# A change to a kernel

A Trainium2 kernel in raw Bass. Each change is traced through the code before it is run; then its result is given, and at the end why.

## The inputs

From the reference program:

~~~python
D_MODEL = 1024
BATCH = 1
SEQ = 512
DEPTH = 2
CHUNK = 64
MEM_LEN = 256
N_A_LAYERS = DEPTH // 2
N_B_LAYERS = DEPTH - N_A_LAYERS
MEM_HEADS = 4
MEM_HEAD_DIM = 64
MEM_W = MEM_HEADS * MEM_HEAD_DIM
MAIN_W = D_MODEL - MEM_W
CONV_W = MAIN_W
CONV_K = 3
DIFF_HEAD_DIM = 64
DIFF_HEADS = MAIN_W // (2 * DIFF_HEAD_DIM)
DIFF_QK = DIFF_HEADS * DIFF_HEAD_DIM
ROPE_DIM = DIFF_HEAD_DIM // 4
ROPE_THETA = 500000.0
D_FF = 4 * D_MODEL
Q_BLOCK = 128
EPS = 1e-6
SUBLN_EPS = 1e-5
DEPTH_2 = 1
D_MIX = D_MODEL
CONV_CH = D_MIX // 2
CONV_GROUPS = 8
CONV_WIDTH = 31
SB_HEADS = 8
SB_HEAD_DIM = 64
SB_WIDTH = SB_HEADS * SB_HEAD_DIM
D_FF_2 = int(math.ceil((8 * D_MODEL / 3) / 256) * 256)
IN_COLS = 2 * CONV_CH + 3 * SB_WIDTH
_drawn_inputs = setup_inputs
def setup_inputs(seed=0):
    out = dict(first_inputs(seed))
    for name, value in second_inputs(seed + 1).items():
        if name != "x":
            out[name + "_2"] = value
    return out
def setup_inputs(seed=0):
    import zlib
    import numpy as np
    out = dict(_drawn_inputs(seed))
    spreads = {}
    factors = {'norm_mlp': 3.811,
     'b_q_norm': 8.0,
     'b_subln': 45.368,
     'kv_norm': 5.144,
     'k_norm': 8.0,
     'mem_norm': 8.0,
     'mem_q_norm': 8.0,
     'mem_k_norm': 8.0,
     'conv_b_2': 22.424,
     'conv_ln_g_2': 117.511,
     'conv_ln_b_2': 200.0,
     'g_pre_mix_2': 8.0,
     'attn_norm_g_2': 64.0,
     'g_post_mix_2': 31.494,
     'g_pre_ffn_2': 24.734,
     'g_post_ffn_2': 34.996}
    for name, (base, spread) in spreads.items():
        noise = np.random.default_rng([zlib.crc32(name.encode()), seed]).standard_normal(out[name].shape)
        drawn = base * np.exp(spread * noise) if base else spread * noise
        out[name] = __import__('jax').numpy.asarray(drawn.astype(out[name].dtype))
    for name, factor in factors.items():
        out[name] = (out[name] * factor).astype(out[name].dtype)
    return out
~~~

## The kernel

This version passes the check below. Parts that the changes do not touch are left out, as marked.

~~~python
import itertools
import math
import numpy as np
import concourse.bass as bass
from concourse import mybir
ALU = mybir.AluOpType
ACT = mybir.ActivationFunctionType
AX = mybir.AxisListType
F32 = mybir.dt.float32
F32R = mybir.dt.float32r
BF16 = mybir.dt.bfloat16
T = 512
D = 1024
# ... lines 14 to 19 left out
NEG = -1e30
# ... lines 21 to 48 left out
def constants():
# ... lines 50 to 54 left out
    chunk = np.where(i[None, :] // 64 <= i[:, None] // 64, 0.0, NEG).astype(np.float32)
# ... lines 56 to 64 left out
    def wait_ge(self, sem, value):
        if value > self.met.get(sem.name, 0):
            self.e.wait_ge(sem, value)
            self.met[sem.name] = value
class Chunk:
    def __init__(self, first, ks, n, tiles, at):
        self.first, self.ks, self.n, self.tiles, self.at = first, ks, n, tiles, at
        self.kts = [len(k) for k in ks]
        self.last = first + len(ks) - 1
def build(nc, cols, ins, out):
    sems = {}
    def S(name):
        if name not in sems:
            sems[name] = nc.alloc_semaphore(f"s_{name}")
        return sems[name]
# ... lines 80 to 92 left out
    banks = [nc.alloc_psum_tensor(f"ps{b}", [128, 512], F32) for b in range(8)]
    X = sb([128, 4, D])
    Ah, Al = sb([128, 8, T], F32R), sb([128, 8, T], F32R)
    a_off, b_off = top[0] - 32768, top[0]
    Bh, Bl = sb([128, 8, T], F32R), sb([128, 8, T], F32R)
# ... lines 98 to 108 left out
    FS = sb([128, 16])
# ... lines 110 to 118 left out
        def take(shape, dt=F32):
            t = place(shape, dt, at[0])
            at[0] += size(shape, dt)
            assert at[0] <= 229344, at[0]
            return t
        take.at = at
        return take
    r_end = 229344 - 4096
    SQ = place([128, D], F32, r_end)
# ... lines 128 to 130 left out
    SL, CH = {}, {}
    n_at = [0]
    def slab(parts, r0, kt, gain=None):
        src, at = [], 0
        for w, c0, n in parts:
            src.append((w[r0:r0 + kt * 128, c0:c0 + n].rearrange("(k p) c -> p k c", p=128), at, n))
            at += n
        slabs.append((src, kt, at, gain, r0 // 128))
        return len(slabs) - 1
    def chunk(parts, ks, tiles=4, gain=None):
        first = len(slabs)
        for k in ks:
            slab(parts, 128 * k[0], len(k), gain)
        c = Chunk(first, ks, sum(p[2] for p in parts), tiles, n_at[0])
        n_at[0] += tiles - 1
        return c
    def by(per, rows=8):
        return [list(range(k, min(k + per, rows))) for k in range(0, rows, per)]
    W = ins
    for l in range(2):
        CH["mem", l] = chunk([(W["w_mem_kv"][l], 0, 512)], by(2), tiles=2)
    CH["qm"] = chunk([(W["a_w_in"][0], 2304, 256)], by(4))
    for j in range(6):
        for c, c0 in enumerate((768, 1536, 0)):
            SL["gate", 3 * j + c] = slab([(W["a_w_in"][0], c0 + j * 128, 128)], 0, 8)
    for l in range(2):
        if l == 0:
            for n in range(2):
                CH["wo", 0, n] = chunk([(W["w_o"][0], 512 * n, 512)], by(2))
        else:
            wq, wkv, wo = W["b_w_q"][0], W["w_kv"], W["w_o"][1]
            CH["qb"] = chunk([(wq, 256, 128), (wq, 640, 384)], by(2), gain="mix1")
            CH["kb"] = chunk([(wkv, 256, 128), (wkv, 640, 128), (wkv, 1280, 256)], by(2), gain="kv")
            CH["qa"] = chunk([(wq, 0, 256), (wq, 384, 256)], by(2), gain="mix1")
            CH["ka"] = chunk([(wkv, 0, 256), (wkv, 384, 256)], by(2), gain="kv")
            CH["va"] = chunk([(wkv, 768, 512)], by(2), gain="kv")
            CH["o1", 0] = chunk([(wo, 0, 512)], [[6, 7], [4, 5]])
            CH["o1", 1] = chunk([(wo, 512, 512)], [[6, 7], [4, 5], [0, 1]])
            CH["o2", 0] = chunk([(wo, 0, 512)], [[0, 1], [2, 3]])
            CH["o2", 1] = chunk([(wo, 512, 512)], [[2, 3]])
        for g in range(4):
            for m in range(8):
                SL["up", l, 8 * g + m] = slab([(W["w_up"][l], (8 * g + m) * 128, 128)], 0, 8)
            for n in range(2):
                CH["down", l, g, n] = chunk([(W["w_down"][l][1024 * g:1024 * g + 1024, :], 512 * n, 512)], by(2))
    w2 = W["w_in_2"][0]
    IN_FIRST = ["g0", "v0", "g3", "v3", "g1", "v1", "g2", "v2", "q0", "k0", "q1", "k1"]
    IN_LATER = ["q2", "k2", "q3", "k3"]
    IN_COL = {"v": 0, "g": 512, "q": 1024, "k": 1536}
    def in_tile(x):
        SL["in", x] = slab([(w2, IN_COL[x[0]] + 128 * int(x[1]), 128)], 0, 8)
    for x in IN_FIRST:
        in_tile(x)
# ... lines 184 to 199 stand in the diff
    def tile_of(c, t):
        return (S("w_used"), c.last + 1) if t == c.tiles - 1 else (S("n_tile"), c.at + t + 1)
    JOB = {n: i for i, n in enumerate(("mem", "mix0", "mlp0", "mix1", "mlp1", "pre_mix", "pre_ffn"))}
    RES = {("wo", 0): 0, ("mlp", 0): 8, ("o1", 0): 40, ("o1", 1): 44, ("o2", 0): 48, ("o2", 1): 52, ("mlp", 1): 56}
    STAT = {n: i for i, n in enumerate(("mem", "mix0", "mlp0", "mix1", "mlp1", "pre_mix", "pre_ffn"))}
    SQN = {n: max(4 * i - 2, 0) for n, i in STAT.items()}
    def x_ready(job, t):
# ... lines 207 to 210 left out
        if job == "pre_ffn":
# ... lines 212 to 220 left out
    def attention_steps(slots, u0, every, after=0):
# ... lines 222 to 229 left out
    PLAN_A = [[] for _ in range(38)]
# ... lines 231 to 352 left out
        for step in [s for slot in plan for s in slot]:
# ... lines 354 to 376 left out
    A.quad, A.after = {}, {}
    for i, a in enumerate(A.head):
        A.quad[a] = i % 2
        A.after[a] = USE[("A",) + list(A.head)[i - 2]] + 1 if i >= 2 else 0
    take = region()
    HSQ = take([128, 12, 64])
    KS = take([128, 2, 2, 256])
# ... lines 384 to 388 left out
    take = region(x_off)
# ... lines 390 to 400 left out
    take = region()
# ... lines 402 to 429 left out
    CC = [(place([128, T], F32R, a_off + 16384 + 4096 * h), place([128, T], F32R, a_off + 18432 + 4096 * h))
# ... lines 431 to 443 left out
    def values_of(g, kb):
        x, h, _ = heads_of(g)
# ... lines 446 to 455 left out
    take = region()
# ... lines 457 to 472 left out
    assert take.at[0] <= r_end, (take.at[0], r_end)
    SPh, SPl, ATh, ATl = (place([128, NC], F32R, b_off + 4 * NC * q) for q in range(4))
    LN_ = place([128, NC], F32, b_off + 16 * NC)
    OSs = [place([128, T], F32, b_off + 20 * NC + 2048 * q) for q in range(2)]
    OQ, TN = SQ[:, 0:512], SQ[:, 512:1024]
    M2h, M2l = Ah, Al
# ... lines 479 to 485 stand in the diff
    assert take.at[0] <= r_end
    def zap(z, c):
        o = 256 * (c == 3)
        return banks[3 * z + min(c, 2)][:, o:o + T - QS0[c]]
    def in_done(x):
        return (S("glu"), GLU.index(int(x[1])) + 1) if x[0] == "v" else (S("in_ev"), EV.index(x) + 1)
    def out_of_7(step):
        kind = step[0]
        if kind == "tile":
            return in_done(step[1])
        if kind == "cv":
            return S("cv_ev"), step[1] + 1
        if kind == "pt":
            return S("pair_n"), step[1] + 1
# ... lines 500 to 505 stand in the diff
            e.dma_start(MEMX[:, t, :], ins["mem"][0, 128 * t:128 * t + 128, :]).then_inc(S(f"memx{t}"), 16)
        for i, (parts, kt, n, _, _) in enumerate(slabs):
            if i == 2:
                for t in range(4):
                    e.dma_start(X[:, t, :], ins["x"][0, 128 * t:128 * t + 128, :]).then_inc(S(f"x{t}"), 16)
            q.wait_ge(S("w_lo"), 2 * (i - N_RAW) + 2)
            dst = RAW[i % N_RAW][:, 0:kt * n].rearrange("p (k c) -> p k c", k=kt)
            for src, c0, c in parts:
                e.dma_start(dst[:, :, c0:c0 + c], src).then_inc(S(f"w_raw{i % N_RAW}"), 16)
        for t in range(4):
            q.wait_ge(S("post_dve"), 5 + t + 1)
            e.dma_start(out[0, 128 * t:128 * t + 128, 0:512], X[:, t, 0:512]).then_inc(S("stored"), 16)
        q.wait_ge(S("stored"), 16 * 8)
    def gpsimd_program(e):
# ... lines 520 to 553 left out
        def rope(buf, t):
# ... lines 555 to 572 left out
            TTT(x2, x2, tr[:, :, 0:8], ALU.add).then_inc(S("roped"), 1)
# ... lines 574 to 583 left out
        for step in PLAN_C:
# ... lines 585 to 588 left out
            elif step[0] == "cv":
                taps = CV_GROUPS[step[1]]
                for part in ([k for k in taps if k < 16], [k for k in taps if k >= 16]):
# ... lines 592 to 594 left out
                    q.wait_ge(S("w_used"), SL["in", "k3"] + 1)
# ... lines 596 to 603 left out
        q.wait_ge(S("values"), 8)
        q.wait_ge(S("mix_lo"), 4)
        q.wait_ge(S("pair_lo"), 4)
        e.dma_start(GP[:, :], ins["g_post_mix_2"].broadcast_to([128, D])).then_inc(S("gp"), 16)
        def post(c):
            for t in range(3):
                q.wait_ge(S("post_v"), 8 * c + 2 * t + 2)
                TTT(X[:, t, 512:1024], TF[:, t, 512:1024], X[:, t, 512:1024], ALU.add).then_inc(S("post_pool"), 1)
        post(0)
        q.wait_ge(S("post_dve"), 5)
        q.wait_ge(S("post_v"), 8)
        e.dma_start(GP[:, :], ins["g_post_ffn_2"].broadcast_to([128, D])).then_inc(S("gp"), 16)
        post(1)
    def tensor_program(e):
# ... lines 618 to 620 left out
        def next_slab():
            i = at["slab"]
            at["slab"] += 1
            q.wait_ge(S("w_lo"), 2 * i + 2)
            return i, WH[i % N_SPLIT], WL[i % N_SPLIT]
        def mm3(ps, lh, ll, rh, rl, start, stop, skip=False):
            k = dict(skip_group_check=True) if skip else {}
            mm(ps, lh, rh, start=start, stop=False, **k)
            mm(ps, lh, rl, start=False, stop=False, **k)
            return mm(ps, ll, rh, start=False, stop=stop, **k)
        def no_step(*a):
            pass
        def tile_t(xh, xl, job, bank, free, turn=no_step, step=no_step):
            i, wh, wl = next_slab()
# ... lines 635 to 645 left out
        def tile_n(c, xh, xl, ready, b0, free, turn=no_step, step=no_step, behind=no_step, done=0):
            n, order = c.n, [k for ks in c.ks for k in ks]
            for j, ks in enumerate(c.ks):
                if j < done:
                    continue
                i, wh, wl = next_slab()
                for t in range(c.tiles):
                    a = slice(t * 128, t * 128 + 128)
                    for r, k in enumerate(ks):
                        turn(j, t, r)
                        ready(k)
                        if k == order[0]:
                            free(t)
                        m = mm3(banks[b0 + t][:, 0:n], xh[:, k, a], xl[:, k, a], wh[:, r * n:r * n + n],
                                wl[:, r * n:r * n + n], k == order[0], k == order[-1])
                    if t == c.tiles - 1:
                        m.then_inc(S("w_used"), 1)
                    elif k == order[-1]:
                        m.then_inc(S("n_tile"), 1)
                    if t % 2 == 1:
                        step(2 * j + t // 2)
                    behind(j, t)
        def turned(job):
            return lambda k: q.wait_ge(S("turn_lo"), 8 * JOB[job] + k + 1)
        def turn(src, job, k, ts, last):
            for t in ts:
                q.wait_ge(*x_ready(job, t))
                i = e.transpose(banks[4 + k % 4][:, 128 * t:128 * t + 128], src[:, t, 128 * k:128 * k + 128], IDENT)
            if last:
                i.then_inc(S("turn_ps"), 1)
        def turn_first(src, job, tiles=4):
            for ts in (range(tiles - 1), (tiles - 1,)):
                for k in range(4):
                    turn(src, job, k, ts, ts[-1] == tiles - 1)
        def turn_next(src, job, k, tiles=4):
# ... lines 681 to 684 left out
        def turn_in_chunk(src, job, tiles=4):
            return lambda j, t, k: (turn_next(src, job, 4 + 2 * t + k, tiles) if j == 0 and 2 * t + k < 4 else None)
        def spread(x, job):
# ... lines 688 to 762 left out
            def step(h):
                for s in A.plan[2 * n + h]:
                    mem_step(A, *s)
# ... lines 766 to 772 left out
        def into_residual(key, xh, xl, ready, base, b0=(4, 0)):
# ... lines 774 to 825 left out
        held = []
        def piece(c, j, t, ks):
            chunk = CH[c]
            if t == 0 and ks[0] == chunk.ks[j][0]:
                held[:] = next_slab()
            _, wh, wl = held
            b = t if c == ("o2", 1) else 4 + t
            out = isinstance(c, tuple)
            for k in ks:
                a = slice(128 * t, 128 * t + 128)
                if not out:
                    q.wait_ge(S("turn_lo"), 8 * JOB["mix1"] + 4 * (k // 4) + t + 1)
                    xh, xl = Ah[:, k, a], Al[:, k, a]
                else:
# ... lines 840 to 843 left out
                    xh, xl = CC[k][0][:, a], CC[k][1][:, a]
                first, last = k == chunk.ks[0][0], k == chunk.ks[-1][-1]
# ... lines 846 to 964 left out
        def v2_slab(j):
            c = CH["v2"]
            _, wh, wl = next_slab()
            for t in range(4):
                if j == 0:
                    q.wait_ge(S("spread"), 2)
# ... lines 971 to 974 left out
                if t == 3:
                    m.then_inc(S("w_used"), 1)
# ... lines 977 to 1014 left out
        def values(u):
# ... lines 1016 to 1024 left out
            i.then_inc(S("values"), 1)
# ... lines 1026 to 1034 left out
        def block_step(kind, *a):
# ... lines 1036 to 1038 left out
            if kind == "tile":
# ... lines 1040 to 1042 left out
                if n == 0:
                    q.wait_ge(S("turn_lo"), 8 * JOB["pre_mix"] + 8)
# ... lines 1045 to 1051 left out
            elif kind == "va":
                values(a[0])
# ... lines 1054 to 1084 left out
                q.wait_ge(S("rs_n"), 3 * USE["ln",] + 3)
                for t in range(4):
                    m = e.transpose(banks[7][:, 128 * t:128 * t + 128], LNR[:, t:t + 1].broadcast_to([128, 128]), IDENT)
                m.then_inc(S("ln_ps"), 1)
        def mixed_ready(k):
            if k < 4:
# ... lines 1091 to 1123 stand in the diff
            for n in range(2 * f):
                tile_t(Ah, Al, "pre_ffn", n % 4, lambda: ffn_free(g, n),
                       turn_in_tile(X, "pre_ffn") if g == 0 and n == 0 else no_step)
# ... lines 1127 to 1139 stand in the diff
        at = {"hi": 0}
        e.dma_start(CON[:, :], ins["con"][:, 0:320]).then_inc(S("con"), 16)
        e.dma_start(COL[:, :], ins["pack"]).then_inc(S("col"), 16)
        e.dma_start(CT[:, :], ins["con"][:, 320:832]).then_inc(S("con2"), 16)
        e.preload_act_table_set("natural_log_exp_and_others")
        def weights(to):
            for i in range(at["hi"], min(to, NSLAB)):
                _, kt, n, gain, k0 = slabs[i]
                for h in range(2):
                    a = slice(h * kt * n // 2, (h + 1) * kt * n // 2)
                    q.wait_ge(S(f"w_raw{i % N_RAW}"), 16 * raw_loads(i))
                    q.wait_ge(S("w_used"), i - N_SPLIT + 1)
                    g = col(gain, k0 + h) if gain else 1.0
                    act(WH[i % N_SPLIT][:, a], RAW[i % N_RAW][:, a], ACT.Copy, scale=g).then_inc(S("w_hi"), 1)
                at["hi"] = i + 1
        def square(src, job, t):
            q.wait_ge(*x_ready(job, t))
            if job == "pre_ffn":
                q.wait_ge(S("post_dve"), min(t + 1 + (t == 3), 5))
            q.wait_ge(S("sq"), SQN[job] + t)
            act(SQ[:, :], src[:, t, :], ACT.Square, accum_out=sums(job)[:, t:t + 1]).then_inc(S("sq"), 1)
        def rsqrt(use, n):
            u = USE[use]
            v, r, g = (SM[:, u % 4, 16 * j:16 * j + n] for j in range(3))
            q.wait_ge(S("rs_v"), u + 1)
            act(r, v, ACT.Ln).then_inc(S("rs_l"), 1)
            q.wait_ge(S("rs_l"), u + 1)
            act(g, r, ACT.Exp, scale=-0.5).then_inc(S("rs_e"), 1)
        def turn(job, dst, gain, k, tiles=4):
            q.wait_ge(S("turn_ps"), 8 * JOB[job] + k + 1)
            q.wait_ge(S("col"), 16)
            act(dst[:, k, 0:128 * tiles], banks[4 + k % 4][:, 0:128 * tiles], ACT.Copy, scale=col(gain, k)).then_inc(
                S("turn_hi"), 1)
        def spread(n):
            q.wait_ge(S("spread_ps"), n + 1)
            act(RB[:, :], banks[7][:, :], ACT.Copy).then_inc(S("spread"), 1)
        def mem_step(m, kind, *a):
            p, step = m.pre, (kind,) + a
            turns = banks[m.tb]
            if kind == "na":
                if a[0] == "k":
                    q.wait_ge(S("ks"), 2 * a[1] + a[2] + 1)
                    src = KS[:, a[1], a[2], :]
                else:
                    q.wait_ge(S("qs"), a[1] + 1)
                    src = m.q(a[1])
                q.wait_ge(S("rs_v"), m.after[a])
                act(m.scratch[m.quad[a]], src.rearrange("p (h d) -> p h d", h=4), ACT.Square).then_inc(S("head_sq"), 1)
            elif kind == "nb":
                rsqrt((m.name,) + a, 4)
            elif kind in ("kt", "qt", "t", "o"):
                q.wait_ge(S(p + "b6"), m.bank6[step] + 1)
                if kind == "kt":
                    l, pr = a
                    act(KMh[l][:, pr, :], turns[:, 0:256], ACT.Copy, scale=col(f"memk{l}")).then_inc(S(p + "b6_hi"), 1)
# ... lines 1195 to 1197 left out
                elif kind == "t":
                    q.wait_ge(S(p + "pv"), a[0])
                    act(m.PH[:, :], turns[:, :], ACT.Copy).then_inc(S(p + "b6_hi"), 1)
                else:
                    act(m.cc(a[0])[0], turns[:, 0:256].rearrange("p (a b) -> p a b", a=2), ACT.Copy).then_inc(
                        S(p + "b6_hi"), 1)
            elif kind == "x":
                u, i, pr = a[0], a[0] // 2, a[0] % 2
                M = m.MX[:, u % 4, :]
# ... lines 1207 to 1209 left out
                for hh in range(2):
                    sc = 0.125 if m.l == 0 else RQ["QB"][:, i, 4 + 2 * pr + hh:5 + 2 * pr + hh]
                    act(m.EX[:, u % 2, 256 * hh:256 * hh + 256], banks[m.lb + hh][:, 0:256], ACT.Exp,
                        bias=M[:, 2 + hh:3 + hh], scale=sc, accum_out=M[:, 4 + hh:5 + hh]).then_inc(S(p + "exp"), 1)
# ... lines 1214 to 1221 left out
        for l in range(2):
# ... lines 1223 to 1231 left out
            for t in range(2):
                q.wait_ge(*tile_of(c, t))
                q.wait_ge(S("rs_n"), 3 * USE["mem"] + 3)
                r = rms("mem", t, 1)
                act(KS[:, l, t, :], banks[2 * l + t][:, 0:256], ACT.Copy, scale=r).then_inc(S("ks"), 1)
                act(VMh[l][:, t, :], banks[2 * l + t][:, 256:512], ACT.Copy, scale=r).then_inc(S("mem_v_hi"), 1)
# ... lines 1238 to 1242 left out
        for t in range(4):
            q.wait_ge(*tile_of(c, t))
            q.wait_ge(S("rs_n"), 3 * USE["mix0"] + 3)
            act(QS[:, t, :], banks[t][:, 0:256], ACT.Copy, scale=rms("mix0", t, 1)).then_inc(S("qs"), 1)
        spread(0)
        def gate_hi(j):
            q.wait_ge(S("gate_out"), j + 1)
            q.wait_ge(S("w_used"), CH["mem", 1].last + 1)
            act(Bh[:, j, :], G[:, j % 2, :], ACT.Copy).then_inc(S("gate_hi"), 1)
# ... lines 1252 to 1304 left out
        def unit_step(kind, *a):
# ... lines 1306 to 1371 left out
            elif kind == "X":
                u, i = a[0], a[0] % 4
                nk = 128 * (i + 1)
                M = B.MX[:, u % 4, :]
# ... lines 1376 to 1380 left out
                for w, E in ((0, E1[:, u % 3, 0:nk]), (1, E2[:, u % 2, 0:nk])):
                    b, c0 = logits_at(i, w)
                    act(E, banks[b][:, c0:c0 + nk], ACT.Exp, bias=M[:, 2 + w:3 + w], scale=r[:, w:w + 1],
                        accum_out=M[:, 4 + w:5 + w]).then_inc(S("df_exp"), 1)
            elif kind == "O":
# ... lines 1386 to 1391 left out
                act(OQ1[:, :], OS[:, :], ACT.Square).then_inc(S("sub_sq"), 1)
            elif kind == "R":
                rsqrt(("sub",) + a, 4)
            elif kind == "C":
# ... lines 1396 to 1399 left out
                act(CC[HEADS[g]][0][:, :], OT[:, :], ACT.Copy).then_inc(S("sub_hi"), 1)
# ... lines 1401 to 1424 left out
        act(CWH[:, :], COL[:, cols["convw"] + 3:cols["convw"] + 124:4], ACT.Copy).then_inc(S("cw"), 1)
        def block_step(kind, *a):
# ... lines 1427 to 1438 left out
            elif kind == "lo" and a[0] == "v3":
                q.wait_ge(*in_done("v3"))
                act(GLH[:, :], GL[:, 3, :], ACT.Copy).then_inc(S("cv_h"), 1)
            elif kind == "lo" and a[0] in QK:
# ... lines 1443 to 1445 left out
                act((QZh if x[0] == "q" else KZh)[:, p, :], QKS[:, i % 2, :], ACT.Copy).then_inc(S("qk_hi"), 1)
            elif kind == "v2_out":
                for t in range(4):
                    q.wait_ge(*tile_of(CH["v2"], t))
                    act(VZh[:, t, :], banks[4 + t][:, :], ACT.Copy, scale=rms("pre_mix", t, 1)).then_inc(S("vz_hi"), 1)
# ... lines 1451 to 1461 left out
            elif kind == "sl":
# ... lines 1463 to 1465 left out
                act(SPh[:, :], LN_[:, :], ACT.Copy).then_inc(S("sp_hi"), 1)
# ... lines 1467 to 1473 left out
            elif kind == "ah":
                u = a[0]
                q.wait_ge(S("sb_exp"), 3 * u + 3)
                q.wait_ge(S("values"), u)
                act(ATh[:, :], TT[:, :], ACT.Copy).then_inc(S("at_hi"), 1)
            elif kind == "kp":
                u = a[0]
                r = slice(64 * (u % 2), 64 * (u % 2) + 64)
                q.wait_ge(S("values"), u + 1)
                q.wait_ge(S("pair_n"), u // 2 - 1)
                act(OSs[u // 2 % 2][r, :], banks[6][r, :], ACT.Copy).then_inc(S("keep"), 1)
                if u % 2:
                    q.wait_ge(S("keep"), u + 1)
                    q.wait_ge(S("pair_ps"), u // 2)
                    act(OQ, OSs[u // 2 % 2][:, :], ACT.Square).then_inc(S("pair_sq"), 1)
# ... lines 1489 to 1491 left out
            elif kind == "pr":
                rsqrt(("pair",) + a, 8)
                q.wait_ge(S("rs_n"), 3 * USE["pair", a[0]] + 3)
                q.wait_ge(S("pair_lo"), a[0])
                act(TN.rearrange("p (a b) -> p a b", a=8), HST[:, 0:8].unsqueeze(2).broadcast_to([128, 8, 64]),
                    ACT.Copy).then_inc(S("pair_b"), 1)
            elif kind == "pl":
                p = a[0]
                q.wait_ge(S("pair_n"), p + 1)
                q.wait_ge(S("w_used"), SL["in", "k3"] + 1)
                act(M2h[:, 4 + p, :], TN, ACT.Copy).then_inc(S("pair_hi"), 1)
            elif kind == "ln_sub":
                q.wait_ge(S("tap"), len(TAPS))
                q.wait_ge(S("cv_g"), 1)
                for j in range(4):
                    q.wait_ge(S("ln_dve"), j + 1)
                    act(GL[:, j, 0:T], CV[:, j, :], ACT.Square).then_inc(S("ln_act"), 1)
            elif kind == "ln_rs":
                rsqrt(("ln",), 4)
            elif kind == "silu":
                j = a[0]
                q.wait_ge(S("ln_dve"), j + 5)
                act(CV[:, j, :], CV[:, j, :], ACT.Silu, bias=col("lnb", j), scale=col("lng", j)).then_inc(S("ln_act"), 1)
                q.wait_ge(S("ln_act"), j + 5)
                q.wait_ge(S("cv_used"), len(CV_GROUPS))
                act(M2h[:, j, :], CV[:, j, :], ACT.Copy).then_inc(S("mix_hi"), 1)
                if j == 3:
# ... lines 1519 to 1548 stand in the diff
            turn("pre_ffn", Ah, "pre_ffn", k)
        for t in range(2, 4):
            square(X, "pre_ffn", t)
        weights(SL["gt", 0] + 2)
        for k in range(4, 8):
            turn("pre_ffn", Ah, "pre_ffn", k)
# ... lines 1555 to 1561 stand in the diff
                weights(SL["gt", m] + 3)
                if m == 0:
                    spread(2)
                if m > F0[g]:
                    h2_hi(g, m - 1)
                q.wait_ge(S("gate2"), 2 * m + 1)
                act(T5[:, m % 2, :], T5[:, m % 2, :], ACT.Silu).then_inc(S("silu"), 1)
                weights(SL["u2", m] + 3)
# ... lines 1570 to 1587 stand in the diff
            else:
                q.wait_ge(S("post_dve"), 10)
            e.dma_start(out[0, 128 * t:128 * t + 128, 512:1024], X[:, t, 512:1024]).then_inc(S("stored"), 16)
    def vector_program(e):
        q = Lane(e)
        tt, ts, stt = e.tensor_tensor, e.tensor_scalar, e.scalar_tensor_tensor
        at = {"lo": 0}
        def weights(to):
            for i in range(at["lo"], min(to, NSLAB)):
                _, kt, n, gain, k0 = slabs[i]
                for h in range(2):
                    a = slice(h * kt * n // 2, (h + 1) * kt * n // 2)
                    q.wait_ge(S("w_hi"), 2 * i + h + 1)
                    lo, raw, hi = WL[i % N_SPLIT][:, a], RAW[i % N_RAW][:, a], WH[i % N_SPLIT][:, a].bitcast(F32)
                    if gain:
                        stt(lo, raw, col(gain, k0 + h), hi, ALU.mult, ALU.subtract).then_inc(S("w_lo"), 1)
                    else:
                        tt(lo, raw, hi, ALU.subtract).then_inc(S("w_lo"), 1)
                at["lo"] = i + 1
        def rsqrt_a(use, src, n, scale, eps):
            u = USE[use]
            q.wait_ge(S("rs_n"), 3 * (u - 4) + 3)
            ts(SM[:, u % 4, 0:n], src, scale, eps, ALU.mult, ALU.add).then_inc(S("rs_v"), 1)
        def rsqrt_b(use, dst, n):
# ... lines 1612 to 1614 left out
            tt(r, g, g, ALU.mult).then_inc(S("rs_n"), 1)
            q.wait_ge(S("rs_n"), 3 * u + 1)
            stt(r, r, -0.5, v, ALU.mult, ALU.mult).then_inc(S("rs_n"), 1)
            q.wait_ge(S("rs_n"), 3 * u + 2)
            stt(dst, r, 1.5, g, ALU.add, ALU.mult).then_inc(S("rs_n"), 1)
        def stats(job, n=4):
            q.wait_ge(S("sq"), SQN[job] + n)
            rsqrt_a(job, sums(job, n), n, 1.0 / D, EPS)
            rsqrt_b(job, rms(job, 0, n), n)
        def turn(job, hi, lo, gain, k, tiles=4):
            q.wait_ge(S("turn_hi"), 8 * JOB[job] + k + 1)
            n = 128 * tiles
            stt(lo[:, k, 0:n], banks[4 + k % 4][:, 0:n], col(gain, k), hi[:, k, 0:n].bitcast(F32), ALU.mult,
                ALU.subtract).then_inc(S("turn_lo"), 1)
        def mem_step(m, kind, *a):
            p, step = m.pre, (kind,) + a
            turns = banks[m.tb]
            if kind in ("na", "nb"):
# ... lines 1633 to 1635 left out
                if kind == "na":
                    q.wait_ge(S("head_sq"), h + 1)
                    e.tensor_reduce(st[:, 4:8], m.scratch[z], AX.X, ALU.add).then_inc(S("head_sum"), 1)
                    q.wait_ge(S("head_sum"), h + 1)
                    rsqrt_a((m.name,) + a, st[:, 4:8], 4, 1.0 / 64, EPS)
                else:
# ... lines 1642 to 1644 left out
                    tt(v, v, st[:, 0:4].unsqueeze(2).broadcast_to([128, 4, 64]), ALU.mult).then_inc(S("head"), 1)
            elif kind in ("kt", "qt", "t", "o"):
# ... lines 1647 to 1655 left out
                elif kind == "t":
                    tt(m.PL[:, :], turns[:, :], m.PH[:, :].bitcast(F32), ALU.subtract).then_inc(S(p + "b6_lo"), 1)
                else:
                    h, lo = m.cc(a[0])
                    tt(lo, turns[:, 0:256].rearrange("p (a b) -> p a b", a=2), h.bitcast(F32), ALU.subtract).then_inc(
                        S(p + "b6_lo"), 1)
            elif kind == "s":
                u, i, pr = a[0], a[0] // 2, a[0] % 2
                M = m.MX[:, u % 4, :]
                q.wait_ge(S(p + "out"), u - 3)
                for hh in range(2):
                    q.wait_ge(S(p + "logits"), 2 * u + hh + 1)
                    e.tensor_reduce(M[:, hh:hh + 1], banks[m.lb + hh][:, 0:256], AX.X, ALU.max).then_inc(S(p + "max"), 1)
                q.wait_ge(S(p + "max"), 3 * u + 2)
                if m.l == 0:
                    ts(M[:, 2:4], M[:, 0:2], -0.125, None, ALU.mult).then_inc(S(p + "max"), 1)
                else:
                    q.wait_ge(S("rs_n"), 3 * USE["B", "QB", i] + 3)
                    stt(M[:, 2:4], M[:, 0:2], -1.0, RQ["QB"][:, i, 4 + 2 * pr:6 + 2 * pr], ALU.mult, ALU.mult).then_inc(
                        S(p + "max"), 1)
            elif kind == "x":
                u = a[0]
                M = m.MX[:, u % 4, :]
                q.wait_ge(S(p + "exp"), 2 * u + 2)
                e.reciprocal(M[:, 6:8], M[:, 4:6]).then_inc(S(p + "recip"), 1)
            elif kind == "v":
                u, i, pr = a[0], a[0] // 2, a[0] % 2
                M = m.MX[:, u % 4, :]
# ... lines 1684 to 1822 left out
        def unit_step(kind, *a):
# ... lines 1824 to 1873 left out
            elif kind == "D":
                u, i = a[0], a[0] % 4
                nk = 128 * (i + 1)
                M = B.MX[:, u % 4, :]
# ... lines 1878 to 1886 left out
                x, _, _ = heads_of(u // 4)
# ... lines 1888 to 1890 left out
            elif kind == "X":
                u = a[0]
                M = B.MX[:, u % 4, :]
# ... lines 1894 to 1959 left out
        tt(CWL[:, :], COL[:, cols["convw"] + 3:cols["convw"] + 124:4], CWH[:, :].bitcast(F32), ALU.subtract).then_inc(
            S("cw"), 1)
        done = 0
        def taps(n):
            nonlocal done
            for i in range(done, min(done + n, len(TAPS))):
                j, k = TAPS[i]
                done = i + 1
                q.wait_ge(S("glu"), GLU.index(j) + 1)
                q.wait_ge(S("tap"), i)
                if k == 0:
                    ts(CV[:, j, :], GL[:, j, 0:T], col("convw", j), col("convb", j), ALU.mult, ALU.add).then_inc(
                        S("tap"), 1)
                else:
                    stt(CV[:, j, :], GL[:, j, k:k + T], col("convw", 4 * k + j), CV[:, j, :], ALU.mult, ALU.add).then_inc(
                        S("tap"), 1)
        def tile_out(x):
            ps = banks[IN_FIRST.index(x) % 4 if x in IN_FIRST else 7][:, :]
            q.wait_ge(S("w_used"), SL["in", x] + 1)
            q.wait_ge(S("spread"), 2)
            if x[0] == "g":
# ... lines 1981 to 1983 left out
                tt(T4[:, j % 2, :], ps, RB[:, :], ALU.mult).then_inc(S("in_ev"), 1)
            elif x[0] == "v":
# ... lines 1986 to 1988 left out
                tt(GL[:, int(x[1]), 30:30 + T], ps, T4[:, j % 2, :], ALU.mult).then_inc(S("glu"), 1)
            else:
                i = QK.index(x)
                q.wait_ge(S("qk_lo"), i - 1)
                stt(QKS[:, i % 2, :], ps, 0.125 if x[0] == "q" else 1.0, RB[:, :], ALU.mult, ALU.mult).then_inc(
                    S("in_ev"), 1)
        def block_step(kind, *a):
# ... lines 1996 to 2001 left out
            elif kind == "lo" and a[0] == "v3":
                q.wait_ge(S("cv_h"), 1)
                tt(GLL[:, :], GL[:, 3, :], GLH[:, :].bitcast(F32), ALU.subtract).then_inc(S("cv_g"), 1)
            elif kind == "lo" and a[0] in QK:
# ... lines 2006 to 2009 left out
                tt(lo[:, p, :], QKS[:, i % 2, :], hi[:, p, :].bitcast(F32), ALU.subtract).then_inc(S("qk_lo"), 1)
# ... lines 2011 to 2015 left out
            elif kind == "sp":
                u = a[0]
                q.wait_ge(S("sb_l"), u + 1)
                for b in range(3):
                    o = slice(ZOF[b], ZOF[b] + ZN[b])
                    stt(LN_[:, o], banks[3 * (u % 2) + b][:, 0:ZN[b]], 0.0, LN_[:, o], ALU.max, ALU.add).then_inc(S("sp"), 1)
            elif kind == "sl":
                u = a[0]
                q.wait_ge(S("sp_hi"), u + 1)
                tt(SPl[:, :], LN_[:, :], SPh[:, :].bitcast(F32), ALU.subtract).then_inc(S("sp_lo"), 1)
            elif kind == "at":
                u = a[0]
                q.wait_ge(S("at_hi"), u + 1)
                tt(ATl[:, :], TT[:, :], ATh[:, :].bitcast(F32), ALU.subtract).then_inc(S("at_lo"), 1)
            elif kind == "co" and a[0] > 0:
                q.wait_ge(S("cv_used"), a[0] + 1)
                q.wait_ge(S("cv_ev"), a[0])
                tt(CV[:, 3, :], banks[7][:, :], CV[:, 3, :], ALU.add).then_inc(S("cv_ev"), 1)
# ... lines 2034 to 2039 left out
            elif kind == "pt":
                p = a[0]
                q.wait_ge(S("pair_t"), p + 1)
                q.wait_ge(S("pair_lo"), p)
                stt(TN, banks[7][:, :], col("attng", p), OSs[p % 2][:, :], ALU.mult, ALU.mult).then_inc(S("pair_n"), 1)
            elif kind == "pl":
                p = a[0]
                q.wait_ge(S("pair_hi"), p + 1)
                tt(M2l[:, 4 + p, :], TN, M2h[:, 4 + p, :].bitcast(F32), ALU.subtract).then_inc(S("pair_lo"), 1)
            elif kind == "ln_sub":
                q.wait_ge(S("ln_ps"), 1)
                for j in range(4):
                    stt(CV[:, j, :], banks[7][:, :], -1.0 / 512, CV[:, j, :], ALU.mult, ALU.add).then_inc(S("ln_dve"), 1)
# ... lines 2053 to 2057 left out
            elif kind == "ln_mul":
                q.wait_ge(S("ln_ps"), 3)
                for j in range(4):
                    tt(CV[:, j, :], banks[7][:, :], CV[:, j, :], ALU.mult).then_inc(S("ln_dve"), 1)
            elif kind == "ll":
                j = a[0]
                q.wait_ge(S("mix_hi"), j + 1)
# ... lines 2065 to 2075 stand in the diff
                tt(a, a, rms2("pre_ffn", t, 1), ALU.mult).then_inc(S("post_s"), 1)
                q.wait_ge(S("post_s"), 4 + 3 * t + 2)
            rsqrt_a(("post", c, t), a, 1, 1.0 / D, EPS)
            rsqrt_b(("post", c, t), b, 1)
            q.wait_ge(S("rs_n"), 3 * USE["post", c, t] + 3)
            if c == 1:
                tt(b, b, rms("pre_ffn", t, 1), ALU.mult).then_inc(S("post_s"), 1)
                q.wait_ge(S("post_s"), 4 + 3 * t + 3)
            q.wait_ge(S("gp"), 16 * c + 16)
            for h in range(2):
# ... lines 2086 to 2102 stand in the diff
        for k in range(4, 8):
            turn("pre_ffn", Ah, Al, "pre_ffn", k)
        stats("pre_ffn")
        q.wait_ge(S("rs_n"), 3 * USE["pre_ffn"] + 3)
        tt(rms2("pre_ffn"), rms("pre_ffn"), rms("pre_ffn"), ALU.mult).then_inc(S("rms2"), 1)
        def h2_lo(g, m):
            q.wait_ge(S("h2_hi"), m + 1)
            tt(Bl[:, m - F0[g], :], T6[:, m % 2, :], Bh[:, m - F0[g], :].bitcast(F32), ALU.subtract).then_inc(
                S("h2_lo"), 1)
        for g, f in enumerate(FG):
            for m in range(F0[g], F0[g] + f):
                z = m % 2
                weights(SL["gt", m] + 3)
                n = 2 * (m - F0[g])
                q.wait_ge(S("spread"), 3)
                q.wait_ge(S("w_used"), SL["gt", m] + 1)
                q.wait_ge(S("gate2"), 2 * m - 2)
                tt(T5[:, z, :], banks[n % 4][:, :], RB[:, :], ALU.mult).then_inc(S("gate2"), 1)
                if m > F0[g]:
                    h2_lo(g, m - 1)
                weights(SL["u2", m] + 3)
                q.wait_ge(S("w_used"), SL["u2", m] + 1)
                q.wait_ge(S("silu"), m + 1)
# ... lines 2126 to 2145 stand in the diff
        block.scalar(scalar_program)
        block.gpsimd(gpsimd_program)
        block.sync(sync_program)
_W = ["w_kv", "a_w_in", "b_w_q", "w_mem_kv", "w_o", "w_up", "w_down", "w_in_2", "w_out_2", "w_gate_2", "w_up_2",
      "w_down_2", "x", "mem", "b_q_norm", "k_norm", "b_lam", "g_post_mix_2", "g_post_ffn_2"]
def kernel(**inputs):
# ... lines 2152 to 2158 left out
    ins = {n: nc.dram_tensor(f"in_{n}", a.shape, mybir.dt.from_np(a.dtype), kind="ExternalInput").ap()
           for n, a in host.items()}
    out = nc.dram_tensor("out_0", (1, T, D), F32, kind="ExternalOutput").ap()
# ... lines 2162 to 2164 left out
~~~

## The check

Each version is built for the chip and then run in the instruction-level simulator with its race detector on. The run must end, and the outputs must be finite and agree with the reference within bounds. A version can fail by a data race, a semaphore race, a deadlock, NaN or inf, wrong values, a read of memory that it has not written, or a refusal by the build. The simulator fills memory that was never written with NaN and refuses most reads of bytes that still belong to an earlier tile. The race detector takes semaphore waits and drains, with what follows from them, as order. Queue order serves between TensorE's matmuls and transposes, except in the row-tile case below; on another engine it does not order a compute instruction's write after an earlier compute instruction's read, whatever the distance. It also counts as data races, when nothing orders them, two engines on one PSUM bank and 32-partition quadrant, reads included; two matmuls from different row tiles of one tiling mode into one bank and quadrant; and two Pool instructions in which different Q7 cores both read or both write the same 16 partitions, the cores being counted from each operand's start partition. A wait on an engine's compute instruction covers its earlier compute instructions. Most reads of SBUF or PSUM bytes last written under another tensor's name are refused, padding included.

## Change 1, to the kernel above

~~~diff
--- before.py
+++ after.py
@@ -184,16 +184,21 @@
     CH["v2"] = chunk([(w2, 2048, 512)], by(2))
     for x in IN_LATER:
         in_tile(x)
-    for n in range(2):
-        CH["out", n] = chunk([(W["w_out_2"][0], 512 * n, 512)], [[4, 5], [6, 7], [0, 1], [2, 3]])
+    OUT_KS = [[4, 5], [6, 7], [0, 1], [2, 3]]
+    for n, j in [(n, j) for n in range(2) for j in range(3)] + [(0, 3), (1, 3)]:
+        SL["out", n, j] = slab([(W["w_out_2"][0], 512 * n, 512)], 128 * OUT_KS[j][0], 2)
     FG = (8, 8, 6)
     F0 = (0, 8, 16)
     for g, f in enumerate(FG):
         for m in range(F0[g], F0[g] + f):
             SL["gt", m] = slab([(W["w_gate_2"][0], m * 128, 128)], 0, 8)
             SL["u2", m] = slab([(W["w_up_2"][0], m * 128, 128)], 0, 8)
-        for n in range(2):
-            CH["down2", g, n] = chunk([(W["w_down_2"][0][F0[g] * 128:(F0[g] + f) * 128, :], 512 * n, 512)], by(2, f))
+        w = W["w_down_2"][0][F0[g] * 128:(F0[g] + f) * 128, :]
+        if g < 2:
+            CH["down2", g, 0] = chunk([(w, 0, 512)], by(2, f))
+        DN = [(1, j) for j in range(f // 2)] if g < 2 else [(0, 0), (0, 1), (1, 0), (1, 1), (0, 2), (1, 2)]
+        for n, j in DN:
+            SL["down2", g, n, j] = slab([(w, 512 * n, 512)], 256 * j, 2)
     NSLAB = len(slabs)
     def raw_loads(i):
         return sum(len(slabs[j][0]) for j in range(i % N_RAW, i + 1, N_RAW))
@@ -479,7 +484,7 @@
     DH, DL = place([128, 16, 128], F32R, a_off), place([128, 16, 128], F32R, a_off + 16384)
     LNR = HST[:, 16:20]
     take = region()
-    F = take([128, 4, D])
+    F = take([128, 4, 512])
     GP = take([128, D])
     T5, T6 = take([128, 2, T]), take([128, 2, T])
     TF = take([128, 4, D])
@@ -500,6 +505,10 @@
         if kind == "ln_var":
             return S("rs_v"), USE["ln",] + 1
         return S("ln_dve"), 4 if kind == "ln_sub" else 8
+    def strip_done(name, n, t):
+        if t == 3:
+            return S("w_used"), (SL["out", n, 3] if name == "out" else SL["down2", 2, n, 2]) + 1
+        return S("o_tile" if name == "out" else "d_tile"), 2 * t + n + 1
     def sync_program(e):
         q = Lane(e)
         for t in range(2):
@@ -1091,33 +1100,51 @@
                 q.wait_ge(S("mix_lo"), k + 1)
             else:
                 q.wait_ge(S("pair_lo"), k - 3)
+        def strip(w, ks, t, b, xh, xl, ready, first, last):
+            _, wh, wl = w
+            a = slice(128 * t, 128 * t + 128)
+            for r, k in enumerate(ks):
+                ready(k)
+                c = slice(512 * r, 512 * r + 512)
+                m = mm3(banks[b][:, :], xh[:, k, a], xl[:, k, a], wh[:, c], wl[:, c], first and r == 0,
+                        last and r == len(ks) - 1)
+            return m
+        def out_strip(w, j, n, t):
+            return strip(w, OUT_KS[j], t, 4 * n + t, M2h, M2l, mixed_ready, j == 0, j == 3)
         def out_first(tiles):
             if not held:
                 held[:] = next_slab()
-            c, (_, wh, wl) = CH["out", 0], held
             for t in tiles:
                 q.wait_ge(S("sb_exp"), 21 if t < 3 else 24)
-                for r, k in enumerate(c.ks[0]):
-                    mixed_ready(k)
-                    a = slice(128 * t, 128 * t + 128)
-                    m = mm3(banks[t][:, :], M2h[:, k, a], M2l[:, k, a], wh[:, 512 * r:512 * r + 512],
-                            wl[:, 512 * r:512 * r + 512], r == 0, False)
+                m = out_strip(held, 0, 0, t)
                 if t == 3:
                     m.then_inc(S("w_used"), 1)
+        def last_strips(step, done):
+            w = [next_slab(), next_slab()]
+            for t in range(4):
+                for n in range(2):
+                    m = step(w[n], n, t)
+                    m.then_inc(S("w_used") if t == 3 else S(done), 1)
         held.clear()
         for step in PLAN_C:
             block_step(*step)
         q.wait_ge(S("pair_n"), 4)
-        tile_n(CH["out", 0], M2h, M2l, mixed_ready, 0, lambda t: None, done=1)
         q.wait_ge(S("keep"), 8)
-        tile_n(CH["out", 1], M2h, M2l, mixed_ready, 4, lambda t: None)
-        q.wait_ge(S("f_ev"), 8)
-        turn_first(X, "pre_ffn")
+        for n, j in ((0, 1), (0, 2), (1, 0), (1, 1), (1, 2)):
+            w = next_slab()
+            for t in range(4):
+                m = out_strip(w, j, n, t)
+            m.then_inc(S("w_used"), 1)
+        last_strips(lambda w, n, t: out_strip(w, 3, n, t), "o_tile")
+        for k, ts in ((0, (0, 1, 2)), (1, (0, 1, 2)), (2, (0, 1, 2)), (0, (3,)), (1, (3,)), (2, (3,)), (3, (0, 1, 2, 3))):
+            if k == 3:
+                q.wait_ge(S("post_v"), 8)
+            turn(X, "pre_ffn", k, ts, ts[-1] == 3)
         def ffn_free(g, n):
-            if n < 4 and g < 2:
-                q.wait_ge(S("f_ev"), 8 * g + 4 + n + 1)
+            if n < 4 and g == 0:
+                q.wait_ge(S("post_v"), 2 * n + 1)
             elif n < 4:
-                q.wait_ge(S("f_sum"), 4 + n + 1)
+                q.wait_ge(S("f_ev" if g == 1 else "f_sum"), n + 1)
             else:
                 q.wait_ge(S("gate2"), 2 * F0[g] + n - 3)
         for g, f in enumerate(FG):
@@ -1127,13 +1154,26 @@
                 if g == 0 and n == 0:
                     q.wait_ge(S("turn_lo"), 8 * JOB["pre_ffn"] + 8)
                     spread(X, "pre_ffn")
-            for n in range(2):
-                def down_free(t):
-                    if n == 1:
-                        q.wait_ge(S("f_ev" if g == 0 else "f_sum"), 8 + t + 1 if g == 0 else 8 * (g - 1) + t + 1)
-                    else:
-                        q.wait_ge(S("gate2"), 2 * (F0[g] + f) - 4 + t + 1)
-                tile_n(CH["down2", g, n], Bh, Bl, lambda k: q.wait_ge(S("h2_lo"), F0[g] + k + 1), 0, down_free)
+            def h2_ready(k):
+                q.wait_ge(S("h2_lo"), F0[g] + k + 1)
+            def down_free(t):
+                q.wait_ge(S("gate2"), 2 * (F0[g] + f) - 4 + t + 1)
+            def down_strip(w, j, n, t):
+                if n == 0 and j == 0:
+                    down_free(t)
+                return strip(w, (2 * j, 2 * j + 1), t, 4 * n + t, Bh, Bl, h2_ready, j == 0 and (n == 0 or g == 0),
+                             j == 2 and g == 2)
+            if g < 2:
+                tile_n(CH["down2", g, 0], Bh, Bl, h2_ready, 0, down_free)
+            if g == 0:
+                q.wait_ge(S("turn_lo"), 8 * JOB["pre_ffn"] + 8)
+                q.wait_ge(S("spread"), 3)
+            for n, j in ((1, 0), (1, 1), (1, 2), (1, 3)) if g < 2 else ((0, 0), (0, 1), (1, 0), (1, 1)):
+                w = next_slab()
+                for t in range(4):
+                    m = down_strip(w, j, n, t)
+                m.then_inc(S("w_used"), 1)
+        last_strips(lambda w, n, t: down_strip(w, 2, n, t), "d_tile")
     def scalar_program(e):
         q = Lane(e)
         act = e.activation
@@ -1519,30 +1559,17 @@
                     e.preload_act_table_set("natural_log_exp_and_others")
         for step in PLAN_C:
             block_step(*step)
-        weights(CH["out", 0].first + 3)
-        def f_square(c, n, t):
-            q.wait_ge(S("f_ev" if c == 0 else "f_sum"), 4 * n + t + 1 if c == 0 else 8 + 4 * n + t + 1)
-            if c == 0 and n == 0 and t == 0:
-                q.wait_ge(S("pair_lo"), 4)
-            q.wait_ge(S("f_sq"), 8 * c + 4 * n + t)
-            act(SQ[:, 0:512], F[:, t, 512 * n:512 * n + 512], ACT.Square,
-                accum_out=FS[:, 2 * t + n:2 * t + n + 1]).then_inc(S("f_sq"), 1)
-        def f_copy(c, n, t, b0=0):
-            q.wait_ge(*tile_of(c, t))
-            act(F[:, t, 512 * n:512 * n + 512], banks[b0 + t][:, :], ACT.Copy).then_inc(S("f_ev"), 1)
-        for n in range(2):
-            c = CH["out", n]
-            for j in range(4):
-                weights(c.first + j + 3)
-            for t in range(4):
-                if n == 0 and t == 0:
-                    q.wait_ge(S("values"), 8)
-                    q.wait_ge(S("mix_lo"), 4)
-                    q.wait_ge(S("pair_lo"), 4)
-                f_copy(c, n, t, 4 * n)
-                f_square(0, n, t)
-                if n == 1:
-                    rsqrt(("post", 0, t), 1)
+        def f_square(c, n, t, src):
+            q.wait_ge(S("f_sq"), 8 * c + 2 * t + n)
+            act(SQ[:, 0:512], src, ACT.Square, accum_out=FS[:, 2 * t + n:2 * t + n + 1]).then_inc(S("f_sq"), 1)
+        for i in range(6):
+            weights(SL["out", 0, 0] + i + 3)
+        q.wait_ge(S("pair_lo"), 4)
+        for t in range(4):
+            for n in range(2):
+                q.wait_ge(*strip_done("out", n, t))
+                f_square(0, n, t, banks[4 * n + t][:, :])
+            rsqrt(("post", 0, t), 1)
         for t in range(2):
             square(X, "pre_ffn", t)
         for k in range(4):
@@ -1555,7 +1582,7 @@
         rsqrt("pre_ffn", 4)
         def h2_hi(g, m):
             q.wait_ge(S("gate2"), 2 * m + 2)
-            q.wait_ge(S("w_used"), (CH["down2", g - 1, 1] if g else CH["out", 1]).last + 1)
+            q.wait_ge(S("w_used"), SL["gt", F0[g]])
             act(Bh[:, m - F0[g], :], T6[:, m % 2, :], ACT.Copy).then_inc(S("h2_hi"), 1)
         for g, f in enumerate(FG):
             for m in range(F0[g], F0[g] + f):
@@ -1570,18 +1597,24 @@
             h2_hi(g, F0[g] + f - 1)
             if g == 2:
                 e.preload_act_table_set("natural_log_exp_and_others")
-            for n in range(2):
-                c = CH["down2", g, n]
-                for j in range(len(c.kts)):
+            if g < 2:
+                c = CH["down2", g, 0]
+                for j in range(4):
                     weights(c.first + j + 3)
-                for t in range(4):
-                    if g == 0:
-                        q.wait_ge(S("post_v"), 2 * t + 2)
-                        f_copy(c, n, t)
-                    if g == 2:
-                        f_square(1, n, t)
-                        if n == 1:
-                            rsqrt(("post", 1, t), 1)
+                if g == 0:
+                    for t in range(4):
+                        q.wait_ge(*tile_of(c, t))
+                        act(F[:, t, :], banks[t][:, :], ACT.Copy).then_inc(S("f_ev"), 1)
+                for j in range(4):
+                    weights(c.last + 1 + j + 3)
+            else:
+                weights(NSLAB)
+        for t in range(4):
+            q.wait_ge(S("f_sum"), 4 + t + 1)
+            f_square(1, 0, t, F[:, t, :])
+            q.wait_ge(*strip_done("down2", 1, t))
+            f_square(1, 1, t, banks[4 + t][:, :])
+            rsqrt(("post", 1, t), 1)
         for t in range(4):
             if t < 3:
                 q.wait_ge(S("post_pool"), 3 + t + 1)
@@ -2065,11 +2098,12 @@
                 tt(M2l[:, j, :], CV[:, j, :], M2h[:, j, :].bitcast(F32), ALU.subtract).then_inc(S("mix_lo"), 1)
         for step in PLAN_C:
             block_step(*step)
-        weights(CH["out", 0].first + 3)
+        for i in range(6):
+            weights(SL["out", 0, 0] + i + 3)
         def post(c, t):
             a = FS[:, 2 * t:2 * t + 1]
             b = FS[:, 8 + t:9 + t]
-            q.wait_ge(S("f_sq"), 8 * c + 4 + t + 1)
+            q.wait_ge(S("f_sq"), 8 * c + 2 * t + 2)
             tt(a, a, FS[:, 2 * t + 1:2 * t + 2], ALU.add).then_inc(S("post_s"), 1)
             q.wait_ge(S("post_s"), 4 * c + (t if c == 0 else 3 * t) + 1)
             if c == 1:
@@ -2086,17 +2120,13 @@
                 o = slice(512 * h, 512 * h + 512)
                 if c == 1:
                     q.wait_ge(S("post_pool"), min(t + 1, 3))
-                stt(TF[:, t, o], F[:, t, o], b, GP[:, o], ALU.mult, ALU.mult).then_inc(S("post_v"), 1)
+                src = F[:, t, :] if c == 1 and h == 0 else banks[4 * h + t][:, :]
+                stt(TF[:, t, o], src, b, GP[:, o], ALU.mult, ALU.mult).then_inc(S("post_v"), 1)
                 if h == 0 or t == 3:
                     q.wait_ge(S("post_v"), 8 * c + 2 * t + h + 1)
                     tt(X[:, t, o], TF[:, t, o], X[:, t, o], ALU.add).then_inc(S("post_dve"), 1)
-        for n in range(2):
-            c = CH["out", n]
-            for j in range(4):
-                weights(c.first + j + 3)
-            if n == 1:
-                for t in range(4):
-                    post(0, t)
+        for t in range(4):
+            post(0, t)
         for k in range(4):
             turn("pre_ffn", Ah, Al, "pre_ffn", k)
         weights(SL["gt", 0] + 2)
@@ -2126,20 +2156,24 @@
                 q.wait_ge(S("h2_lo"), m - 1)
                 tt(T6[:, z, :], banks[(n + 1) % 4][:, :], T5[:, z, :], ALU.mult).then_inc(S("gate2"), 1)
             h2_lo(g, F0[g] + f - 1)
-            for n in range(2):
-                c = CH["down2", g, n]
-                for j in range(len(c.kts)):
+            if g < 2:
+                c = CH["down2", g, 0]
+                for j in range(4):
                     weights(c.first + j + 3)
-                if g == 0:
-                    continue
-                for t in range(4):
-                    o = F[:, t, 512 * n:512 * n + 512]
-                    q.wait_ge(*tile_of(c, t))
-                    q.wait_ge(S("f_ev"), 8 + 4 * n + t + 1)
-                    q.wait_ge(S("f_sum"), 8 * (g - 2) + 4 * n + t + 1)
-                    tt(o, banks[t][:, :], o, ALU.add).then_inc(S("f_sum"), 1)
-                    if g == 2 and n == 1:
-                        post(1, t)
+                if g == 1:
+                    for t in range(4):
+                        q.wait_ge(*tile_of(c, t))
+                        q.wait_ge(S("f_ev"), t + 1)
+                        tt(F[:, t, :], banks[t][:, :], F[:, t, :], ALU.add).then_inc(S("f_sum"), 1)
+                for j in range(4):
+                    weights(c.last + 1 + j + 3)
+            else:
+                weights(NSLAB)
+        for t in range(4):
+            q.wait_ge(*strip_done("down2", 0, t))
+            q.wait_ge(S("f_sum"), t + 1)
+            tt(F[:, t, :], banks[t][:, :], F[:, t, :], ALU.add).then_inc(S("f_sum"), 1)
+            post(1, t)
     with nc.Block() as block:
         block.tensor(tensor_program)
         block.vector(vector_program)
~~~

### Trace

1. Hunks in order.
   - Slab list: "out" becomes single slabs in order (0,0),(0,1),(0,2),(1,0),(1,1),(1,2),(0,3),(1,3). "down2" keeps a chunk only for n=0, g<2.
   - `F` shrinks to [128,4,512], moving GP, T5, T6 and TF down 8 KiB.
   - `strip_done` adds semaphores `o_tile` and `d_tile`.
   - Tensor: strips, banks 4n+t, new turn order, new `ffn_free`, n=1 down sums kept in banks 4-7.
   - Scalar: `f_square` reads PSUM directly; copies to F remain only for g=0, n=0; `h2_hi` wait renamed.
   - Vector: `post` reads banks, `f_sum` only for n=0, a final loop does sum plus post.

2. Does PE take slabs in list order? `out_first` takes (0,0); the loop takes `((0, 1), (0, 2), (1, 0), (1, 1), (1, 2))`; `last_strips` takes (0,3),(1,3). For g<2, `tile_n` takes four, then (1,0)..(1,3). For g=2: (0,0),(0,1),(1,0),(1,1), then (0,2),(1,2). All agree with `DN`. Each slab gives one `w_used` at t=3, in slab order. `n_tile` offsets come from `chunk`, and the removed chunks no longer increment it.

3. Can the splitting stall? Let s = SL["out",0,0]. Scalar and Vector run `weights(s+i+3)`, i to 5, covering s..s+7, all eight. Slab s+7 waits `w_used >= s+8-N_SPLIT`. N_SPLIT is left out; with 2, that is s+6, which PE gives before `last_strips`; with 3, earlier still. Holding two slabs therefore works. In g<2, `c.last+1+j+3` ends at c.last+7, covering the four n=1 slabs and the next gt/u2. In g=2, `weights(NSLAB)` follows `h2_hi` and `h2_lo` on their engines, so PE has its activations. No cycle.

4. Strip flags. Out: start at j=0, r=0, stop at j=3. Down n=1: start only at g=0, j=0; g=1 starts with False; g=2 stops at j=2, the last for f=6. Down n=0 at g=2 starts anew after F holds the g=0 and g=1 sums. Does anything clear banks 4-7 between groups? `tile_t` uses `n % 4`, `tile_n` uses b0=0. Turns k=4..7 and the spread come before, and g=0 waits `turn_lo` 56 and `spread` 3, so bank 7 has been read out. The PSUM page says `first_mm` clears only its own bank, so the partial sums survive.

5. Out sums, PSUM sharing. PE writes t=0,n=0 (`o_tile` 1), n=1 (2), ..., t=3 through `w_used`. `strip_done("out",1,2)` gives 6, correct. Scalar squares banks t and 4+t, reaching `f_sq` 2t+2; Vector's `post` waits `f_sq` 2t+2 before reading them. PE is then on other banks, or finished. `stt` has one PSUM tensor input, GP in SBUF and b as a scalar: legal.

6. Turns overwrite banks 4-7 sooner. k=0 at t=0 writes bank 4, last read by post(0,0) h=1 (`post_v` 2). `x_ready` for pre_ffn is left out. The extra `post_dve` wait in `square` fits a `post_pool` value for t<3, and Pool's t-th increment waits `post_v` 2t+2. With that, bank 4 is free at t=0. By k=1, t=2 has been awaited, so `post_v` 6 frees banks 5 and 6. k=3 waits `post_v` 8 for bank 7. Any `x_ready` correct for the X upper half must follow the h=1 read. `turn_ps` rises in order k=0,1,2,3.

7. `ffn_free` at g=0: tile n writes bank n, read by post(0,n) h=0 at `post_v` 2n+1. Exact. g=1: bank n was copied by Scalar, `f_ev` n+1. g=2: Vector's g=1 add, `f_sum` n+1. For n≥4, `gate2` 2F0+n-3 is the read of tile n-4. `down_free` at g=2: 2·22-4+t+1 = 41+t; tile 8+t of that group gives `gate2` 32+8+t+1 = 41+t.

8. Moved buffers. New GP lies where F lay. Its DMA waits `values` 8, `mix_lo` 4, `pair_lo` 4, the set that Scalar's removed copy waited on. TF is first written after `f_sq` 2, which follows `pair_lo` 4 and PE's `o_tile`; PE had waited `mixed_ready` for every k and run all its value work. So the removed waits return by transitivity. F is first written at g=0, far later, and read by Vector at g=1 after `f_ev` t+1. Space shrinks.

9. SQ and FS. `f_square` waits the previous `f_sq`. `square` of pre_ffn rewrites SQ after `rsqrt(("post",0,3))`, whose `rs_v` follows `f_sq` 8. OQ and TN readers end before `pair_lo` 4. At c=1 FS is rewritten after `f_sum` 5, which follows all Vector reads of c=0. TF at c=1 waits `post_pool` for the Pool reads; Vector's own reads are covered by its later waits on `rs_n`.

10. Tail. Vector t: `d_tile` 2t+1, add, `f_sum` 5+t. Scalar waits 4+t+1, squares F, waits `d_tile` 2t+2, squares bank 4+t, giving `f_sq` 8+2t+2. Vector's `post` waits for that. For t=3 both use `w_used` of slabs (n,2). `src` is F for h=0 and bank 4+t for h=1. `rsqrt` and Vector's `rsqrt_a` pair up in turn, without a cycle.

11. `h2_hi` waits `w_used >= SL["gt", F0[g]]`: every earlier slab used, thus the previous group's reads of Bh. Ah as M2h is overwritten only after `turn_ps`, which PE gives after its out strips. `held` keeps slab s from PLAN_C.

12. Weighing: no fault found. Residual risk is in left-out lines: `x_ready`, other users of the removed `CH` keys, and occupants of the region. The riskiest access is the transpose into banks 4-7 right after `post` reads them, closed by `q.wait_ge(*x_ready(job, t))` and `q.wait_ge(S("post_v"), 8)`. The forecast is a pass.

Verdict before the run: it passes the check (chance of passing: 84 in 100).

### Result

The version passed the check.

## Why change 1 passed

A near version deadlocked:

~~~text
DeadlockException: Deadlock detected!
simulate(): machine quiescent with 51 timeline(s) still parked — deadlock:
  core 0 I-13066: parked on SemWait { wait: SyncWait { sync_type: semaphore, id: 189, ant_name: Some("s_w_hi"), wait_mode: sem_ge_imm, wait_value: Some(565), wait_reg: None }, receive_overhead_ns: 7 }
  core 0 I-15804: parked on SemWait { wait: SyncWait { sync_type: semaphore, id: 181, ant_name: Some("s_f_sum"), wait_mode: sem_ge_imm, wait_value: Some(5), wait_reg: None }, receive_overhead_ns: 4 }
[cut]
~~~

From that version to this one:

~~~diff
--- before.py
+++ after.py
@@ -1608,4 +1608,6 @@
                 for j in range(4):
                     weights(c.last + 1 + j + 3)
+            else:
+                weights(NSLAB)
         for t in range(4):
             q.wait_ge(S("f_sum"), 4 + t + 1)
~~~

The easiest place to break is the tail of the weight pipeline. The last group's six "down2" slabs are no longer chunks, so each splitter must be carried to the end explicitly.

Counting the slab list gives `SL["u2", 21]` = 279, the last six slabs as 280 to 285, and `NSLAB` = 286. In the loop over m, the last call `weights(SL["u2", m] + 3)` stops after slab 281. The remaining slabs, 282 to 285, depend on `else: weights(NSLAB)` in both the Scalar and the Vector program.

The near version lacked that `else` on Scalar. Vector's own `weights(NSLAB)` executes `q.wait_ge(S("w_hi"), 2 * i + h + 1)`; for i = 282, h = 0 this is 565, the printed value. Scalar had gone on to `q.wait_ge(S("f_sum"), 4 + t + 1)`, which is 5 at t = 0. Only Vector's final loop, behind its blocked split, raises `f_sum` to 5. That is a cycle; the engine behind each instruction id is likely, since the message does not name it.

With the line present, slab 285 needs `w_used` >= 286 - `N_SPLIT`. If `N_SPLIT` is 2 (its value is left out), that is 284, given before `last_strips` takes slabs 284 and 285. The rule comes from the code's own waits.

The trace in hindsight. The forecast was right. Step 3 decided it: it followed `weights(NSLAB)` on both splitters and found no cycle, which is the place the near version's deadlock marks. It did not count the slabs, but its bounds recount correctly.

Step 3 assumed values for the left-out `N_SPLIT`. Step 6 and the closing risk in step 12 rested on the left-out `x_ready`. The pass settles both for the simulator: the pair splits reach the end, and no race was reported on the transposes into banks 4 to 7. It does not settle them for the chip (not run).

To carry over. When slabs are taken out of chunk loops and reordered, count the last slab index that every splitting engine reaches, and check that none moves on to a wait whose producer still needs an unsplit slab.
